# A change to a kernel

A Trainium2 kernel in Tile. Each change is traced through the code before it is run; then its result is given, and at the end why.

## The inputs

From the reference program:

~~~python
D_MODEL = 1024
BATCH = 1
SEQ = 256
DEPTH = 2
EPS = 1e-6
A_HEADS = 8
A_DHEAD = 64
A_QK = A_HEADS * 2 * A_DHEAD
A_V = A_HEADS * 2 * A_DHEAD
Q_BLOCK = 128
M_HEADS = 8
M_DQK = 64
M_DV = 128
M_QK = M_HEADS * M_DQK
M_V = M_HEADS * M_DV
CONV_K = 4
CHUNK = 64
F_BIAS_OFFSET = 3.0
D_FF = 2816
FFN_SCALE = 0.5
SPLIT_SIZES = [A_QK, A_QK, A_V, M_QK, M_QK, M_V, M_V, M_HEADS, M_HEADS, 2 * D_MODEL]
SPLIT_IDX = [int(v) for v in np.cumsum(SPLIT_SIZES)[:-1]]
C_IN = int(sum(SPLIT_SIZES))
kernel_name = "hybrid_diffattn_mlstm_macaron"
_drawn_inputs = setup_inputs
def setup_inputs(seed: int = 0) -> dict:
    key = jax.random.key(seed)
    ks = iter(jax.random.split(key, 32))
    L = DEPTH
    def nrm(shape, scale):
        return scale * jax.random.normal(next(ks), shape, jnp.float32)
    def gain(shape):
        return 1.0 + nrm(shape, 0.05)
    return {
        "x": nrm((BATCH, SEQ, D_MODEL), 1.0),
        "ffn1_norm_pre": gain((L, D_MODEL)),
        "ffn1_w_gu": nrm((L, D_MODEL, 2 * D_FF), D_MODEL ** -0.5),
        "ffn1_w_down": nrm((L, D_FF, D_MODEL), D_FF ** -0.5),
        "ffn1_norm_post": gain((L, D_MODEL)),
        "mix_norm_pre": gain((L, D_MODEL)),
        "w_in": nrm((L, D_MODEL, C_IN), D_MODEL ** -0.5),
        "attn_lam_q1": nrm((L, A_DHEAD), 0.1),
        "attn_lam_k1": nrm((L, A_DHEAD), 0.1),
        "attn_lam_q2": nrm((L, A_DHEAD), 0.1),
        "attn_lam_k2": nrm((L, A_DHEAD), 0.1),
        "attn_norm_w": gain((L, 2 * A_DHEAD)),
        "conv_w": nrm((L, CONV_K, 2 * M_QK), CONV_K ** -0.5),
        "conv_b": nrm((L, 2 * M_QK), 0.02),
        "igate_b": nrm((L, M_HEADS), 0.1),
        "fgate_b": F_BIAS_OFFSET + nrm((L, M_HEADS), 0.5),
        "mlstm_norm_w": gain((L, M_HEADS, M_DV)),
        "w_proj_a": nrm((L, A_V, D_MODEL), A_V ** -0.5),
        "w_proj_m": nrm((L, M_V, D_MODEL), M_V ** -0.5),
        "gate_b": nrm((L, 2 * D_MODEL), 0.01),
        "w_out": nrm((L, D_MODEL, D_MODEL), D_MODEL ** -0.5),
        "mix_norm_post": gain((L, D_MODEL)),
        "ffn2_norm_pre": gain((L, D_MODEL)),
        "ffn2_w_gu": nrm((L, D_MODEL, 2 * D_FF), D_MODEL ** -0.5),
        "ffn2_w_down": nrm((L, D_FF, D_MODEL), D_FF ** -0.5),
        "ffn2_norm_post": gain((L, D_MODEL)),
    }
def setup_inputs(seed=0):
    import zlib
    import numpy as np
    out = dict(_drawn_inputs(seed))
    spreads = {}
    factors = {'attn_lam_q2': 3.45, 'conv_b': 3.218, 'igate_b': 64.0, 'gate_b': 8.0}
    for name, (base, spread) in spreads.items():
        noise = np.random.default_rng([zlib.crc32(name.encode()), seed]).standard_normal(out[name].shape)
        drawn = base * np.exp(spread * noise) if base else spread * noise
        out[name] = __import__('jax').numpy.asarray(drawn.astype(out[name].dtype))
    for name, factor in factors.items():
        out[name] = (out[name] * factor).astype(out[name].dtype)
    return out
~~~

## The kernel

This version passes the check below. Parts that the changes do not touch are left out, as marked.

~~~python
import heapq
import math
from contextlib import ExitStack
import concourse.bass as bass
import concourse.tile as tile
from concourse import mybir
from concourse.masks import make_identity
from concourse._compat import with_exitstack
F32 = mybir.dt.float32
F32R = mybir.dt.float32r
BF16 = mybir.dt.bfloat16
AF = mybir.ActivationFunctionType
ALU = mybir.AluOpType
AX = mybir.AxisListType
P = 128
D = 1024
KD = D // P
T = 2
FF = 2816
FC = 256
NCH = FF // FC
H = 8
EPS = 1e-6
NEG = -1e30
RAW_BUFS = 5
W_BUFS = 8
MM_NS = 216
TR_NS = 107
WARM0 = 5
WARM1 = 4
AHEAD = 4
# ... lines 32 to 38 stand in the diff
WAIT_XT1 = 2700
WAIT_XT2 = 0
WAIT_MT = 2500
WAIT_HIDDEN = 3200
WAIT_TURN = 5500
WAIT_GATE0 = 2500
WAIT_GATE1 = 9000
WAIT_GATE2 = 7000
WAIT_PROB0 = 3700
WAIT_PROB = 4500
WAIT_PROBT = 2500
WAIT_YA = 4000
WAIT_CONV = 1500
WAIT_NUM = 3200
WAIT_YM = 3800
ATT_AT0 = 0
ATT_AT1 = 600
ATT_STEP0 = 7200
ATT_STEP1 = 7200
REC_AT0 = 1500
REC_AT1 = 500
REC_STEP0 = 7000
REC_STEP1 = 7000
COLS = 49
class WeightStream:
    def __init__(self, nc, raw, hi, lo):
        self.nc, self.raw_pool, self.hi, self.lo = nc, raw, hi, lo
        self.items, self.index, self.left, self.raws, self.done = [], {}, [], {}, {}
        self.loads, self.needs, self.paces = [], [], []
        self.loaded = self.split = self.retired = self.free = 0
        self.last = 0
        self.free = RAW_BUFS
    def _load(self, src, dims, pool=None):
        self.loads.append((src, dims, pool))
        return len(self.loads) - 1
    def _item(self, key, dims, uses, before, after=None, pace=PACE):
        if key is not None:
            self.index[key] = len(self.items)
        self.items.append((dims, before, after))
# ... lines 78 to 124 stand in the diff
        return flat.rearrange(f"p ({' '.join(names)}) -> p {' '.join(names)}", **dict(zip(names, dims)))
    def load_to(self, n):
        while self.loaded < min(n, len(self.loads)):
            i = self.loaded
            src, dims, pool = self.loads[i]
            if pool is None:
# ... lines 131 to 138 stand in the diff
            self.loaded += 1
    def split_parts(self, parts):
        nc = self.nc
        i = self.split
        dims, before, after = self.items[i]
        m = math.prod(dims)
        self.load_to(self.needs[i])
        raw = before()
        if raw is not None:
            hi = self.hi.tile([P, D], F32R, tag="whi", name=f"whi{i}")
            lo = self.lo.tile([P, D], F32R, tag="wlo", name=f"wlo{i}")
            for at in range(0, m, m // parts):
                c = slice(at, at + m // parts)
                nc.scalar.copy(hi[:, c], raw[:, c])
# ... lines 153 to 158 stand in the diff
        self.split += 1
        self.load_to(self.needs[i] + LOADS_AHEAD)
    def split_to(self, n):
        while self.split < min(n, len(self.items)):
            for _ in self.split_parts(1):
                pass
    def tick(self, now):
        while self.retired < self.split and self.left[self.retired] <= 0:
            self.retired += 1
        if self.split < min(self.retired + W_BUFS, len(self.items)) and now >= self.last + self.paces[self.split]:
            self.split_to(self.split + 1)
            self.last = now
    def get(self, key, used):
        i = self.index[key]
        self.split_to(i + 1)
        self.left[i] -= used
        return self.done[i]
class Flow:
    def __init__(self, weights):
        self.now, self.heap, self.count, self.weights = 0, [], 0, weights
    def spawn(self, gen, wait=0):
        task = [False]
        self._push(wait, gen, task)
        return task
    def _push(self, wait, gen, task):
        heapq.heappush(self.heap, (self.now + wait, self.count, gen, task))
        self.count += 1
    def step(self):
        ready, _, gen, task = heapq.heappop(self.heap)
        self.now = max(self.now, ready)
        try:
            cost, wait = next(gen)
        except StopIteration:
            task[0] = True
            return
        self.now += cost
        self._push(wait, gen, task)
    def ran(self, n):
        self.now += MM_NS * n
        while self.heap and self.heap[0][0] <= self.now:
            self.step()
        self.weights.tick(self.now)
    def need(self, *tasks):
        while not all(t[0] for t in tasks):
            self.step()
@with_exitstack
def kernel_body(ctx: ExitStack, tc: tile.TileContext, I, out):
    nc = tc.nc
    x_in = I["x"]
    L = I["w_in"].shape[0]
    ctx.enter_context(tc.manual_schedule(engines={mybir.EngineType.PE}))
    const = ctx.enter_context(tc.tile_pool(name="const", bufs=1))
    big = ctx.enter_context(tc.tile_pool(name="big", bufs=13))
    xtp = ctx.enter_context(tc.tile_pool(name="xtp", bufs=1))
    raw_pool = ctx.enter_context(tc.tile_pool(name="raw", bufs=RAW_BUFS))
    hi_pool = ctx.enter_context(tc.tile_pool(name="whi", bufs=W_BUFS))
    lo_pool = ctx.enter_context(tc.tile_pool(name="wlo", bufs=W_BUFS))
    w4 = ctx.enter_context(tc.tile_pool(name="w4", bufs=4))
    wb = ctx.enter_context(tc.tile_pool(name="wb", bufs=2))
    w2 = ctx.enter_context(tc.tile_pool(name="w2", bufs=4))
    w1 = ctx.enter_context(tc.tile_pool(name="w1", bufs=6))
    sm = ctx.enter_context(tc.tile_pool(name="sm", bufs=3))
    acc = ctx.enter_context(tc.tile_pool(name="acc", bufs=4, space=bass.MemoryType.PSUM))
    mm = ctx.enter_context(tc.tile_pool(name="mm", bufs=2, space=bass.MemoryType.PSUM))
    tr = ctx.enter_context(tc.tile_pool(name="tr", bufs=2, space=bass.MemoryType.PSUM))
# ... lines 224 to 251 stand in the diff
    GLM, GLA = [("gl", 2), ("gl", 3)], [("gl", 0), ("gl", 1)]
    SHAPES = {"va": (4, 256), "vg": (3, 272)}
    def add_chunk(l, c):
        w = I["w_in"][l].rearrange("(k p) c -> p k c", p=P)
        nk, n = SHAPES.get(c[0], (2, 512))
        for k in range(0, KD, nk):
            kk = min(nk, KD - k)
            ks = slice(k, k + kk)
            if c[0] == "vg":
                src = [(w[:, ks, 2304:2560], (slice(None), slice(0, 256))),
                       (w[:, ks, 6144:6160], (slice(None), slice(256, 272)))]
            else:
                at = 2048 if c[0] == "va" else C0[c[0]] + 512 * c[1]
                src = [(w[:, ks, at:at + n], ())]
            W.add((l, "in", c, k // nk), src, (kk, n))
    def add_proj(l, n):
        for k in range(KD):
            W.add((l, n, k), [(I[n][l, k * P:(k + 1) * P, :], ())], (D,))
    for l in range(L):
        add_ffn(l, 1)
        for c in CHUNKS + GLM:
            add_chunk(l, c)
        add_proj(l, "w_proj_a")
        for c in GLA:
            add_chunk(l, c)
        add_proj(l, "w_proj_m")
        add_proj(l, "w_out")
        add_ffn(l, 2)
    x = const.tile([P, T, D], F32, name="x")
    first_row = const.tile([KD, P], F32, name="first_row")
    def x_half(t, hh):
        s = slice(512 * hh, 512 * hh + 512)
        nc.sync.dma_start(out=x[:, t, s], in_=x_in[0, t * P:(t + 1) * P, s])
    nc.scalar.dma_start(out=first_row, in_=I["ffn1_norm_pre"][0].rearrange("(k p) -> k p", p=P))
    x_half(0, 0)
    idle = w1.tile([P, 384], F32, tag="w1", name="idle")
    nc.vector.memset(idle, 0.0)
    W.load_to(2)
    x_half(1, 0)
    x_half(0, 1)
    W.load_to(3)
    x_half(1, 1)
    W.load_to(5)
    ident = const.tile([P, P], F32, name="ident")
    make_identity(nc, ident)
    nhalf = const.tile([P, 16], F32, name="nhalf")
    nc.gpsimd.memset(nhalf, -0.5)
    qmask = const.tile([P, P], F32, name="qmask")
    nc.gpsimd.memset(qmask, 0.0)
    nc.gpsimd.affine_select(out=qmask, in_=qmask, compare_op=ALU.is_ge, fill=NEG, base=0,
                            pattern=[[-1, P]], channel_multiplier=1)
    smask = const.tile([P, P], F32, name="smask")
    nc.gpsimd.memset(smask, 0.0)
    nc.gpsimd.affine_select(out=smask, in_=smask, compare_op=ALU.is_ge, fill=NEG, base=0,
                            pattern=[[1, P]], channel_multiplier=-1)
    econst = const.tile([P, 16], F32, name="econst")
    nc.gpsimd.memset(econst, math.e)
    ones_h = const.tile([H, 256], F32, name="ones_h")
    nc.gpsimd.memset(ones_h, 1.0)
    sel = const.tile([32 + H, H], F32R, name="sel")
    cols = const.tile([P, L * COLS], F32, name="cols")
    lamn = const.tile([P, L], F32, name="lamn")
    gbias = const.tile([P, L, 2 * H], F32, name="gbias")
    def small_operands():
        nc.vector.tensor_tensor(sel, ident[0:32 + H, 0:H], ident[0:32 + H, 32:32 + H], op=ALU.add)
        rows = w1.tile([L * COLS, P], F32, tag="w1", name="rows")
        lamv = [w1.tile([P, 4, 64], F32, tag="w1", name=f"lamv{l}") for l in range(L)]
        for l in range(L):
# ... lines 320 to 326 left out
            for j, n in enumerate(("attn_lam_q1", "attn_lam_k1", "attn_lam_q2", "attn_lam_k2")):
# ... lines 328 to 330 left out
        nc.tensor.transpose(out=pc[:, :L * COLS], in_=rows, identity=ident[:L * COLS, :L * COLS])
        nc.vector.tensor_copy(cols, pc[:, :L * COLS])
        for l in range(L):
# ... lines 334 to 344 left out
            nc.vector.scalar_tensor_tensor(lamn[:, l:l + 1], ex[:, 1:2], -lam_init, ex[:, 0:1],
                                           op0=ALU.add, op1=ALU.subtract)
        yield 107, 0
    def row(ap, nm, after):
        b = wb.tile([P, D], F32, tag="wb", name=nm)
        nc.gpsimd.tensor_copy(b[:, 0:1], after)
        nc.sync.dma_start(out=b, in_=ap.partition_broadcast(P))
        return b
    def split_out(dst_h, dst_l, src, ns):
        nc.scalar.copy(dst_h, src)
        yield 0, 250 + ns
        nc.vector.tensor_tensor(dst_l, src, dst_h.bitcast(F32), op=ALU.subtract)
    def columns_split_out(dst_h, dst_l, src, w, nm):
        s = w2.tile([P, 4, P], F32, tag="w2", name=nm)
        nc.vector.tensor_tensor(s, src, w.unsqueeze(2).broadcast_to([P, 4, P]), op=ALU.mult)
        yield 0, 800
        yield from split_out(dst_h, dst_l, s, 480)
    def scaled_split_out(dst_h, dst_l, src, w):
        nc.scalar.activation(dst_h, src, AF.Copy, scale=w)
        yield 0, 800
        nc.vector.scalar_tensor_tensor(dst_l, src, w, dst_h.bitcast(F32), op0=ALU.mult, op1=ALU.subtract)
    def new_xT(t, nm):
        return tuple(xtp.tile([P, KD, P], F32R, tag=f"xT{p}{t}", name=f"{nm}{p}{t}") for p in "hl")
    def transposes(src, g, nm):
        pt = tr.tile([P, 4, P], F32, tag="tr", name=f"{nm}p{g}")
        for j in range(4):
            k = 4 * g + j
            nc.tensor.transpose(out=pt[:, j, :], in_=src[:, k * P:(k + 1) * P], identity=ident)
        return pt
    def transposed(src, xT, nm):
        pts = []
        for g in range(2):
            pts.append(transposes(src, g, nm))
            yield 4 * TR_NS, 200 + WAIT_XT2
            nc.scalar.copy(xT[0][:, 4 * g:4 * g + 4, :], pts[g])
        for g in range(2):
            yield 0, 400
            hi = xT[0][:, 4 * g:4 * g + 4, :]
            nc.vector.tensor_tensor(xT[1][:, 4 * g:4 * g + 4, :], pts[g], hi.bitcast(F32), op=ALU.subtract)
    def squares(src, scale, nm, halves):
        ss = sm.tile([P, 2], F32, tag="ss", name=f"{nm}_ss")
        for hh in halves:
            junk = w2.tile([P, 512], BF16, tag="junk", name=f"{nm}_j{hh}", bufs=2)
            nc.scalar.activation(junk, src[:, 512 * hh:512 * hh + 512], AF.Square, scale=scale,
                                 accum_out=ss[:, hh:hh + 1])
        return ss
    def rsqrt(dst, ss, eps, nm):
        v = sm.tile([P, 1], F32, tag="rv", name=f"{nm}_v")
        nc.gpsimd.tensor_scalar(v, ss[:, 0:1], ss[:, 1:2], eps, op0=ALU.add, op1=ALU.add)
# ... lines 394 to 397 left out
    class Sublayer:
# ... lines 399 to 403 left out
        def begin(self):
            self.post = self.pre = None
            if self.pre_row is not None:
                self.rt = sm.tile([P, T], F32, tag="rt", name=f"{self.nm}rt", bufs=2)
                self.xT, self.tasks, self.rests = [None] * T, [None] * T, [[True]] * T
        def load(self, after):
            self.post = row(self.post_row, f"{self.nm}post", after)
            if self.pre_row is not None:
                self.pre = row(self.pre_row, f"{self.nm}pre", after)
        def prepare(self, t):
            self.yw = w4.tile([P, D], F32, tag="w4", name=f"{self.nm}yw{t}")
# ... lines 415 to 420 left out
        def finish(self, t):
# ... lines 422 to 425 left out
            def update(s):
                nc.vector.scalar_tensor_tensor(x[:, t, s], yw[:, s], r, x[:, t, s], op0=ALU.mult, op1=ALU.add)
            if self.pre is None:
# ... lines 429 to 432 left out
            xw = w4.tile([P, D], F32, tag="w4", name=f"{self.nm}xw{t}")
            xT = new_xT(t, f"{self.nm}xT")
            def task():
                yield 0, WAIT_RMS
                for s in hs:
                    update(s)
                    nc.vector.tensor_tensor(xw[:, s], x[:, t, s], self.pre[:, s], op=ALU.mult)
                yield 0, WAIT_XT1 if t else WAIT_XT
                if t == 1:
                    W.tick(W.last + PACE)
                yield from transposed(xw, xT, f"{self.nm}xT{t}")
                inverse_rms(t, self.rt, f"{self.nm}n{t}")
            self.xT[t] = xT
            self.tasks[t] = self.rests[t] = flow.spawn(task())
            W.last = flow.now + HOLD
    def mm3(ps, s, w, first, last):
        sh, sl = s
        wh, wl = w
        nc.tensor.matmul(ps, lhsT=sh, rhs=wh, start=first, stop=False)
        flow.ran(1)
        nc.tensor.matmul(ps, lhsT=sh, rhs=wl, start=False, stop=False)
        flow.ran(1)
        nc.tensor.matmul(ps, lhsT=sl, rhs=wh, start=False, stop=last)
        flow.ran(1)
    def new_y(nm):
        return [acc.tile([P, 512], F32, tag="acc", name=f"{nm}_{hh}") for hh in range(2)]
    def dense(y, s, w, first, last, halves=(0, 1)):
        for hh in halves:
            c = slice(512 * hh, 512 * hh + 512)
            mm3(y[hh], s, (w[0][:, c], w[1][:, c]), first, last)
    def dense_tail(ys, n, ks, operand, weights, prepare, half, finish):
        for t in range(T):
            prepare(t)
            for hh in range(2):
                for k in ks:
                    dense(ys[t], operand(t, k), weights(k, 512), k == 0, k == n - 1, (hh,))
                half(t, ys[t][hh], hh)
            finish(t)
    def turns(c, ahead):
        all_k, head, rest = range(KD), range(ahead), range(ahead, KD)
        if c == 0:
            return [(0, 0, all_k), (0, 1, head), (1, 0, all_k)] if ahead else [(0, 0, all_k), (1, 0, all_k)]
        return [(0, 0, rest if c == 1 else all_k), (1, 0, all_k)]
    def new_ps(nm, ks):
        pool, tag = (mm, "mm") if len(ks) == KD else (acc, "acc")
        return pool.tile([P, 512], F32, tag=tag, name=nm)
    def ffn(l, n, sub_in, so):
        hT = {}
        tasks = {}
        def hidden(c, t, ps, rt):
            sg = w1.tile([P, FC], F32, tag="w1", name=f"sg{l}{n}_{c}_{t}")
            nc.scalar.activation(sg, ps[:, 0:FC], AF.Silu, scale=rt)
            yield 0, 600
            hh = w1.tile([P, FC], F32, tag="w1", name=f"hh{l}{n}_{c}_{t}")
            nc.vector.scalar_tensor_tensor(hh, ps[:, FC:], rt, sg, op0=ALU.mult, op1=ALU.mult)
            yield 0, WAIT_HIDDEN
            pt = tr.tile([P, 2, P], F32, tag="tr", name=f"hp{l}{n}_{c}_{t}")
            for j in range(2):
                nc.tensor.transpose(out=pt[:, j, :], in_=hh[:, j * P:(j + 1) * P], identity=ident)
            yield 2 * TR_NS, 200
            yield from split_out(hT[c][0][:, t], hT[c][1][:, t], pt, 264)
        pss = {}
        S = {}
        def new_hT(c):
            pair = big.tile([P, 2, T, 2, P], F32R, tag="big", name=f"hT{l}{n}_{c}")
            hT[c] = [pair[:, p] for p in range(2)]
        def sums():
            (h0, l0), (h1, l1) = sub_in.xT
            f = [w4.tile([P, KD, P], F32, tag="w4", name=f"xf{l}{n}_{t}") for t in range(T)]
            for t, (h, lo) in enumerate(sub_in.xT):
                nc.vector.tensor_tensor(f[t], h.bitcast(F32), lo.bitcast(F32), op=ALU.add)
                yield 0, 2500
            a = {(t, i): f[t].rearrange("p (k i) q -> p i k q", i=2)[:, i] for t in range(T) for i in range(2)}
            raw = {}
            for name, x0, y0, op in (("s1", a[1, 0], a[1, 1], ALU.add), ("s2", "s1", a[0, 0], ALU.subtract),
                                     ("s3", a[0, 0], a[1, 0], ALU.subtract), ("s4", a[0, 1], "s2", ALU.subtract)):
                raw[name] = w2.tile([P, 4, P], F32, tag="w2", name=f"{name}{l}{n}")
                nc.vector.tensor_tensor(raw[name], raw.get(x0, x0) if isinstance(x0, str) else x0,
                                        raw[y0] if isinstance(y0, str) else y0, op=op)
                yield 0, 1500
            for name in ("s1", "s2", "s3", "s4"):
                S[name] = big.tile([P, 2, 4, P], F32R, tag="big", name=f"S{name}{l}{n}")
                yield from split_out(S[name][:, 0], S[name][:, 1], raw[name], 500)
                yield 0, 1500
        def two_chunks(c):
            flow.need(summed)
            key = (l, n, "gu", c)
            x = {f"a{t + 1}{i + 1}": [[sub_in.xT[t][p][:, 2 * k + i, :] for k in range(4)] for p in range(2)]
                 for t in range(T) for i in range(2)}
            for name in S:
                x[name] = [[S[name][:, p, k, :] for k in range(4)] for p in range(2)]
            def product(a, b):
                ps = mm.tile([P, 512], F32, tag="mm", name=f"{a}{l}{n}_{c}")
                for k in range(4):
                    m, h = divmod(k, 2)
                    w = [z[:, h, :] for z in W.get((key, b, m), 512)]
                    mm3(ps, (x[a][0][k], x[a][1][k]), w, k == 0, k == 3)
                return ps
            def room(nm):
                return w2.tile([P, 512], F32, tag="w2", name=f"{nm}{l}{n}_{c}")
            def ready(cc, t, ps):
                if cc not in hT:
                    new_hT(cc)
                tasks[cc, t] = flow.spawn(hidden(cc, t, ps, sub_in.rt[:, t:t + 1]))
            def add(out, ps, other):
                nc.vector.tensor_tensor(out, ps, other, op=ALU.add)
            c11, u2, u3, c22 = (room(nm) for nm in ("c11", "u2", "u3", "c22"))
            nc.scalar.copy(c11, product("a11", "11"))
            add(u2, product("s2", "t2"), c11)
            add(c11, product("a12", "21"), c11)
            ready(c, 0, c11)
            add(u3, product("s3", "t3"), u2)
            p5 = product("s1", "t1")
            add(c22, p5, u3)
            ready(c + 1, 1, c22)
            add(u2, p5, u2)
            add(u3, product("a22", "t4"), u3)
            ready(c, 1, u3)
            add(u2, product("s4", "22"), u2)
            ready(c + 1, 0, u2)
        def gu(c, t, ks):
            flow.need(sub_in.tasks[t])
            xh, xl = sub_in.xT[t]
            if ks[0] == 0:
                pss[c, t] = new_ps(f"gu{l}{n}_{c}_{t}", ks)
            for k in ks:
                w = [p[:, k % 2].rearrange("p g f -> p (g f)") for p in W.get((l, n, "gu", c, k // 2), 2 * FC)]
                mm3(pss[c, t], (xh[:, k, :], xl[:, k, :]), w, k == 0, k == KD - 1)
            if ks[-1] == KD - 1:
                flow.need(sub_in.rests[t])
                if t == 0:
                    new_hT(c)
                tasks[c, t] = flow.spawn(hidden(c, t, pss.pop((c, t)), sub_in.rt[:, t:t + 1]))
        def operand(t, k):
            c, j = divmod(k, 2)
            flow.need(tasks[c, t])
# ... lines 569 to 585 stand in the diff
                        dense(ys[t], operand(t, k), weights(k, D), k == 0, False)
            if c == 0:
                ys = [new_y(f"y{l}{n}_{t}") for t in range(T)]
            if c == 3:
                so.load(hT[2][0][:, 0, 0, 0:1].bitcast(F32))
        dense_tail(ys, 2 * NCH, range(2 * NCH - 4, 2 * NCH), operand, weights, so.prepare,
                   lambda t, y, hh: so.half(t, y, hh, 1.0 / 16.0), so.finish)
    def mix(l, sub_in, so):
        cb = l * COLS
        rt = sub_in.rt
        rq = sm.tile([P, T], F32, tag="rq", name=f"rq{l}", bufs=2)
        rh = sm.tile([P, T], F32, tag="rh", name=f"rh{l}", bufs=2)
        pss = {}
        def columns(c, t, ks, handle):
            nk, n = SHAPES.get(c[0], (2, 512))
            flow.need(sub_in.tasks[t])
            xh, xl = sub_in.xT[t]
            if ks[0] == 0:
                pss[c, t] = new_ps(f"in{l}_{c[0]}{c[1]}_{t}", ks)
            for k in ks:
                w = [p[:, k % nk] for p in W.get((l, "in", c, k // nk), n)]
                mm3(pss[c, t][:, :n], (xh[:, k, :], xl[:, k, :]), w, k == 0, k == KD - 1)
            if ks[-1] == KD - 1:
                flow.need(sub_in.rests[t])
                if c == CHUNKS[0]:
                    nc.vector.tensor_scalar_mul(rq[:, t:t + 1], rt[:, t:t + 1], 0.125)
                    nc.vector.tensor_scalar_mul(rh[:, t:t + 1], rt[:, t:t + 1], 0.5)
                handle(t, pss.pop((c, t)))
        def chunk(c, handle):
            at = (CHUNKS + GLM + GLA).index(c)
            for t, i, ks in turns(at, sub_in.ahead):
                columns(CHUNKS[at + i] if i else c, t, ks, handle)
        def proj(n, sT, tasks):
            ys = [new_y(f"{n}{l}_{t}") for t in range(T)]
            def operand(t, k):
                flow.need(*tasks[t])
                return sT(t, k)
            def weights(k, used):
                return W.get((l, n, k), used)
            for t in range(T):
                for k in range(KD // 2):
                    dense(ys[t], operand(t, k), weights(k, D), k == 0, False)
            return ys, KD, range(KD // 2, KD), operand, weights
        qT, kT, v, qk, mv, hm, mo = ({} for _ in range(7))
        yaT, ymT = {}, {}
        joins = {}
        pairs = [False] * (H // 2)
        tasks = {}
        def to_T(dst, scale, g, nm):
            dst[g] = bt(f"{nm}T{l}_{g}").rearrange("p (h q) -> p h q", h=4)
            def turn(t, ps):
                s = w2.tile([P, 512], F32, tag="w2", name=f"{nm}{l}_{g}_{t}")
                nc.scalar.activation(s, ps, AF.Copy, scale=scale[:, t:t + 1])
                yield 0, WAIT_TURN
                pt = tr.tile([P, 4, P], F32, tag="tr", name=f"{nm}p{l}_{g}_{t}")
                for j in range(4):
                    nc.tensor.transpose(out=pt[:, j, :], in_=s[:, j * P:(j + 1) * P], identity=ident)
                yield 4 * TR_NS, 200
                nc.vector.tensor_copy(dst[g][:, :, t * P:(t + 1) * P], pt)
            def handle(t, ps):
                tasks[nm, g, t] = flow.spawn(turn(t, ps))
# ... lines 647 to 652 left out
        def gates():
# ... lines 654 to 657 left out
            na, e, d, s, s2, a, b, lf = (s16(n) for n in ("na", "ge", "gd", "gs", "gs2", "ga", "gb", "glf"))
# ... lines 659 to 665 left out
            nc.vector.tensor_tensor(s2, s, s, op=ALU.mult)
            nc.vector.tensor_scalar_mul(a, s2, 1.0 / 15.0)
            for n in (13, 11, 9, 7, 5, 3):
                yield 0, 300
                nc.vector.scalar_tensor_tensor(b, a, 1.0 / n, s2, op0=ALU.add, op1=ALU.mult)
                a, b = b, a
            nc.vector.scalar_tensor_tensor(b, a, 1.0, s, op0=ALU.add, op1=ALU.mult)
            nc.vector.tensor_scalar_min(na, fg, 0.0)
            nc.vector.scalar_tensor_tensor(lf, b, -2.0, na, op0=ALU.mult, op1=ALU.add)
# ... lines 675 to 684 left out
            nc.vector.tensor_tensor_scan(F, ones_h, gT[:, 256:], 0.0, op0=ALU.mult, op1=ALU.add)
            nc.vector.tensor_tensor(g, gT[:, 0:256], F, op=ALU.subtract)
            yield 0, 600
            nc.vector.tensor_tensor_scan(M, g, g, 0.0, op0=ALU.max, op1=ALU.max)
            nc.vector.tensor_tensor(m, F, M, op=ALU.add)
            for dst, src in ((slice(0, 256), slice(0, 256)), (slice(256, 384), slice(128, 256))):
                nc.vector.tensor_scalar_mul(nMh[:, dst], M[:, src], -1.0)
                nc.vector.scalar_tensor_tensor(nMl[:, dst], M[:, src], -1.0, nMh[:, dst].bitcast(F32),
                                               op0=ALU.mult, op1=ALU.subtract)
# ... lines 694 to 705 left out
        def v0(half):
            def handle(t, ps):
                dst = v[0][:, t, 2 * half:2 * half + 2, :].rearrange("p h d -> p (h d)")
                nc.scalar.activation(dst, ps[:, 0:256], AF.Copy, scale=rt[:, t:t + 1])
                if half:
                    nc.vector.scalar_tensor_tensor(gsb[:, t, :], ps[:, 256:272], rt[:, t:t + 1], gbias[:, l, :],
                                                   op0=ALU.mult, op1=ALU.add)
# ... lines 713 to 715 left out
        def group_norm(src, g, mul, eps, nm):
            sq = w4.tile([P, T, 4, P], F32, tag="w4", name=f"{nm}sq{l}_{g}")
            yield 0, 200
            nc.scalar.activation(sq, src, AF.Square)
# ... lines 720 to 722 left out
            nc.vector.tensor_scalar(ss, ss, mul, eps, op0=ALU.mult, op1=ALU.add)
# ... lines 724 to 726 left out
            nc.vector.tensor_tensor(src, src, r.rearrange("p (t h) -> p t h", t=T).unsqueeze(3).broadcast_to([P, T, 4, P]),
                                    op=ALU.mult)
        def join(key, n, then, wait):
            joins[key] = joins.get(key, 0) + 1
            if joins[key] == n:
                tasks[key] = flow.spawn(then, wait)
        def attend(h, o):
# ... lines 734 to 742 left out
            sums = sm.tile([P, T, 2], F32, tag="sums", name=f"sums{nm}")
# ... lines 744 to 747 left out
            def maxima(mp):
                dg = S[mp][:, P:3 * P].rearrange("p (b k) -> p b k", b=2)
                nc.vector.tensor_tensor(dg, dg, qmask.unsqueeze(1).broadcast_to([P, 2, P]), op=ALU.add)
                nc.vector.tensor_reduce(nmx[:, 1, mp:mp + 1], d1[mp], axis=AX.X, op=ALU.max, negate=True)
                nc.vector.tensor_reduce(nmx[:, 0, mp:mp + 1], d0[mp], axis=AX.X, op=ALU.max, negate=True)
            def exps(mp):
                nc.scalar.activation(p1[:, mp, :], d1[mp], AF.Exp, bias=nmx[:, 1, mp:mp + 1],
                                     accum_out=sums[:, 1, mp:mp + 1])
                nc.scalar.activation(p0[:, mp, :], d0[mp], AF.Exp, bias=nmx[:, 0, mp:mp + 1],
                                     accum_out=sums[:, 0, mp:mp + 1])
# ... lines 758 to 769 left out
            nc.vector.reciprocal(rec, sums)
            ratio = sm.tile([P, T], F32, tag="ratio", name=f"ratio{nm}")
            nc.vector.scalar_tensor_tensor(ratio, sums[:, :, 0], lamn[:, l:l + 1], rec[:, :, 1],
                                           op0=ALU.mult, op1=ALU.mult)
            a = w1.tile([P, 3, P], F32, tag="w1", name=f"a{nm}")
            nc.vector.scalar_tensor_tensor(a[:, 0, :], p0[:, 1, :], ratio[:, 0:1], p0[:, 0, :],
                                           op0=ALU.mult, op1=ALU.add)
            nc.vector.scalar_tensor_tensor(a[:, 1:3, :].rearrange("p b k -> p (b k)"), p1[:, 1, :],
                                           ratio[:, 1:2], p1[:, 0, :], op0=ALU.mult, op1=ALU.add)
# ... lines 779 to 804 left out
        def conv(c, base):
            s = w4.tile([P, T, 512], F32, tag="w4", name=f"{c[0]}{l}")
            def turn():
                for jp in range(2):
# ... lines 809 to 824 left out
                    for n in (2, 1, 0):
                        yield 0, 800
                        for j in range(2):
                            o = 3 - n
                            nc.vector.scalar_tensor_tensor(ys[j][:, o:], pt[:, j, :T * P - o], w[j][n], ys[j][:, o:],
                                                           op0=ALU.mult, op1=ALU.add)
# ... lines 831 to 835 left out
                    for j in range(2):
                        nc.vector.scalar_tensor_tensor(qk[jp][:, base // 2 + j, :], th[:, j, :], 1.0, ys[j],
                                                       op0=ALU.add, op1=ALU.mult)
            def handle(t, ps):
                nc.scalar.activation(s[:, t, :], ps, AF.Copy, scale=rt[:, t:t + 1])
                if t == 1:
                    tasks[c[0]] = flow.spawn(turn(), WAIT_CONV)
# ... lines 843 to 850 left out
        def recur(i):
# ... lines 852 to 859 left out
            for cols_out, src, dst in ((slice(0, 256), slice(0, P), slice(0, 2 * P)),
                                       (slice(256, 384), slice(P, 2 * P), slice(P, 2 * P))):
                for j in range(2):
                    r = slice(64 * j, 64 * j + 64)
                    nc.tensor.matmul(Ss[j][:, cols_out], lhsT=qk[g][r, 2 + i % 2, src], rhs=qk[g][r, i % 2, dst],
                                     start=True, stop=True)
            yield 1100, 200
            for j in range(2):
                A, h = As[j], 2 * i + j
                dg = A.rearrange("p (a b) -> p a b", a=2)[:, :, 0:P]
                nc.vector.tensor_tensor(dg, dg, smask.unsqueeze(1).broadcast_to([P, 2, P]), op=ALU.add)
# ... lines 871 to 877 left out
                flow.spawn(recurred(h, ps), WAIT_NUM)
            pairs[i] = True
        def recurred(h, ps):
# ... lines 881 to 889 left out
            dn = sm.tile([P, T], F32, tag="dn", name=f"dn{nm}")
            nc.vector.tensor_tensor(dn, num[:, :, P], em[:, :, h], op=ALU.max)
            nc.vector.scalar_tensor_tensor(dn, num[:, :, P], -1.0, dn, op0=ALU.mult, op1=ALU.max)
            rc = sm.tile([P, T], F32, tag="rc", name=f"rc{nm}")
            nc.vector.reciprocal(rc, dn)
# ... lines 895 to 899 left out
        def normed(g):
            yield from group_norm(hm[g], g, 4.0 / P, 4.0 * EPS, "hn")
            join(("ym", g), 2, gated(g), 200)
        def gated(g):
            hs = hm[g].rearrange("p t h v -> p t (h v)")
            ms = mo[g].rearrange("p t h v -> p t (h v)")
            nc.vector.scalar_tensor_tensor(hs, ms, 1.0, hs, op0=ALU.add, op1=ALU.mult)
# ... lines 907 to 915 left out
        def to_mo(g):
            mo[g] = bt(f"mo{l}_{g}").rearrange("p (t h v) -> p t h v", t=T, h=4)
            def handle(t, ps):
                nc.scalar.activation(mo[g][:, t].rearrange("p h d -> p (h d)"), ps, AF.Tanh, scale=rh[:, t:t + 1])
                if t == 1:
                    join(("ym", g), 2, gated(g), 1000)
            return handle
        def spread(first, heads, start, step):
            for i, h in enumerate(heads):
                flow.spawn(first(h), start + step * i)
        def need_joined(key):
            while key not in tasks:
                flow.step()
            flow.need(tasks[key])
        chunk(("q", 0), to_T(qT, rq, 0, "q"))
        so.load(rt[:, 0:1])
# ... lines 932 to 935 left out
        tasks["gates"] = flow.spawn(gates(), WAIT_GATE0)
        o0 = w4.tile([P, T, 4, P], F32, tag="w4", name=f"o{l}_0")
# ... lines 938 to 943 left out
        o1 = w4.tile([P, T, 4, P], F32, tag="w4", name=f"o{l}_1")
# ... lines 945 to 948 left out
        flow.need(tasks["gates"], tasks["mq"], tasks["mk"])
# ... lines 950 to 966 left out
        def to_gate(i):
            s = slice(512 * (i % 2), 512 * (i % 2) + 512)
            def gate(t, ps):
                z = w2.tile([P, 512], F32, tag="w2", name=f"gz{l}_{i}_{t}")
                nc.vector.scalar_tensor_tensor(z, ps, rt[:, t:t + 1], gb[i], op0=ALU.mult, op1=ALU.add)
                yield 0, 1000
                if i < 2:
                    nc.scalar.activation(z, z, AF.Tanh, scale=0.5)
                    yield 0, 800
                    nc.vector.scalar_tensor_tensor(ma[t][:, s], z, 1.0, ma[t][:, s], op0=ALU.add, op1=ALU.mult)
# ... lines 977 to 980 left out
            def handle(t, ps):
                tasks["gate", i, t] = flow.spawn(gate(t, ps))
# ... lines 983 to 994 left out
        flow.need(tasks["gate", 1, 0])
        mT, merged, u = [None] * T, [[None], [None]], {}
        def u_tile(t):
            u[t] = w4.tile([P, D], F32, tag="w4", name=f"mu{l}_{t}")
        def merge(t, y, hh):
            s = slice(512 * hh, 512 * hh + 512)
            nc.vector.scalar_tensor_tensor(u[t][:, s], gm[t][:, s], 1.0, y, op0=ALU.add, op1=ALU.mult)
            nc.vector.tensor_tensor(u[t][:, s], u[t][:, s], ma[t][:, s], op=ALU.add)
        def merge_done(t):
            mT[t] = new_xT(t, f"mT{l}")
            merged[t][0] = flow.spawn(transposed(u[t], mT[t], f"mT{l}_{t}"), WAIT_MT)
# ... lines 1006 to 1011 left out
    order = [(l, n) for l in range(L) for n in range(3)]
    subs = []
    for i, (l, n) in enumerate(order):
        after = order[i + 1] if i + 1 < len(order) else None
        subs.append(Sublayer(i, I[norms[n][1]][l], I[norms[after[1]][0]][after[0]] if after else None))
    sub = Sublayer(-1, None, I["ffn1_norm_pre"][0])
    sub.begin()
    first_cols = const.tile([P, KD], F32, name="first_cols")
# ... lines 1020 to 1022 left out
    def first_split(t, g, n=2):
# ... lines 1024 to 1030 left out
        for m, ks in ms:
            yield from split_out(sub.xT[t][0][:, ks, :], sub.xT[t][1][:, ks, :], m, 0)
            yield
    def first_square(t, hh):
# ... lines 1035 to 1039 left out
        if hh == 1:
            rsqrt(sub.rt[:, t:t + 1], first_ss[t], EPS, f"n0{t}")
    def run(gen):
        for _ in gen:
            pass
    def first_chunk(gu):
        W.last = 10 ** 9
        gu(0, 0, range(0, 3))
        first_T(1, 0)
        run(first_split(1, 0))
        gu(0, 0, range(3, 4))
        run(W.split_parts(1))
        first_square(0, 0)
        gu(0, 1, range(0, 2))
# ... lines 1054 to 1056 left out
        gu(0, 1, range(2, 4))
# ... lines 1058 to 1060 left out
        gu(0, 0, range(4, 6))
        run(W.split_parts(1))
        gu(0, 1, range(4, 6))
        run(W.split_parts(1))
        first_square(1, 1)
        W.last = flow.now - PACE
        gu(0, 0, range(6, 8))
        gu(0, 1, range(6, 8))
    for t in range(T):
        sub.xT[t] = new_xT(t, "x0T")
    def keep_busy(n):
        pi = tr.tile([P, 512], F32, tag="tr", name=f"idle{n}")
        for _ in range(n):
            nc.tensor.matmul(pi[:, 0:P], lhsT=idle[:, 0:P], rhs=idle[:, P:2 * P], start=True, stop=True)
    with tc.manual_schedule(engines={mybir.EngineType.Activation, mybir.EngineType.DVE}):
# ... lines 1076 to 1078 left out
        nc.tensor.transpose(out=pc[:, :KD], in_=first_row, identity=ident[:KD, :KD])
        nc.vector.tensor_copy(first_cols, pc[:, :KD])
# ... lines 1081 to 1084 left out
        w = W.split_parts(2)
        next(w)
        next(stages)
        for _ in range(3):
# ... lines 1089 to 1091 left out
        run(W.split_parts(2))
    sub.tasks = sub.rests = [[True]] * T
    sub.first_chunk = first_chunk
    flow.spawn(small_operands(), 60000)
    for i, (l, n) in enumerate(order):
        so = subs[i]
        so.begin()
        if n == 1:
            mix(l, sub, so)
        else:
            ffn(l, 1 if n == 0 else 2, sub, so)
        sub = so
# ... lines 1104 to 1126 left out
~~~

## The check

Each version is built for the chip and then run in the instruction-level simulator with its race detector on. The run must end, and the outputs must be finite and agree with the reference within bounds. A version can fail by a data race, a semaphore race, a deadlock, NaN or inf, wrong values, a read of memory that it has not written, or a refusal by the build. The simulator fills memory that was never written with NaN and refuses most reads of bytes that still belong to an earlier tile. Tile gives a tile its slot at its first write; tiles of one tag take their slots in the order in which the code first writes them, while other ready work may be reordered; a deadlock over slots is found when the kernel is built. The race detector takes semaphore waits and drains, with what follows from them, as order. Queue order serves between TensorE's matmuls and transposes, except in the row-tile case below; on another engine it does not order a compute instruction's write after an earlier compute instruction's read, whatever the distance. It also counts as data races, when nothing orders them, two engines on one PSUM bank and 32-partition quadrant, reads included; two matmuls from different row tiles of one tiling mode into one bank and quadrant; and two Pool instructions in which different Q7 cores both read or both write the same 16 partitions, the cores being counted from each operand's start partition. A wait on an engine's compute instruction covers its earlier compute instructions. Most reads of SBUF or PSUM bytes last written under another tensor's name are refused, padding included.

## Change 1, to the kernel above

~~~diff
--- before.py
+++ after.py
@@ -32,7 +32,9 @@
 PACE = 3600
 PACE_B = 1300
 LOADS_AHEAD = 8
-BLOCKS = (2, 6)
+BLOCKS0 = (6,)
+BLOCKS = (3, 7)
+PACE_A = 2300
 HOLD = 4700
 WAIT_RMS = 1600
 WAIT_XT = 1700
@@ -78,47 +80,46 @@
         self.left.append(uses * math.prod(dims) if key is not None else 0)
         self.needs.append(len(self.loads))
         self.paces.append(pace)
-    def add(self, key, src, dims):
+    def add(self, key, src, dims, pace=PACE):
         i = self._load(src, dims)
         def before():
             self.free += 1
             return self.raws.pop(i)
-        self._item(key, dims, T, before)
+        self._item(key, dims, T, before, None, pace)
     def add_blocks(self, key, b, pools):
         nc = self.nc
         dims = (2, 512)
         L, R = {}, self.raws
-        sub = lambda o, x, y: nc.vector.tensor_tensor(R[o], R[x], R[y], op=ALU.subtract)
         def load(*names):
             for n in names:
                 L[n] = self._load(b[n], dims, pools.get(n[0]))
-        def keep(n):
-            return lambda: R[L[n]]
-        load(("11", 0), ("11", 1))
+        def sub(o, x, y, m):
+            def do():
+                if (o, m) not in L:
+                    L[o, m] = (key, o, m)
+                    pool, tag = pools[o]
+                    R[L[o, m]] = pool.tile([P, D], F32, tag=tag, name=f"{o}{m}")
+                nc.vector.tensor_tensor(R[L[o, m]], R[L[x, m]], R[L[y, m]], op=ALU.subtract)
+            return do
         for m in range(2):
-            self._item((key, "11", m), dims, 1, keep(("11", m)), None, PACE_B)
-        for m in range(2):
-            load(("12", m), ("22", m))
-            def prep(m=m):
-                sub(L["11", m], L["12", m], L["11", m])
-                L["t2", m] = (key, m)
-                pool, tag = pools["t2"]
-                R[L["t2", m]] = pool.tile([P, D], F32, tag=tag, name=f"t2{m}")
-                sub(L["t2", m], L["22", m], L["11", m])
-                sub(L["12", m], L["22", m], L["12", m])
-            self._item(None, dims, 0, prep, None, PACE_B)
-        for m in range(2):
-            self._item((key, "t2", m), dims, 1, keep(("t2", m)), None, PACE_B)
-        load(("21", 0), ("21", 1))
-        for m in range(2):
-            def done(m=m):
-                sub(L["t2", m], L["21", m], L["t2", m])
-                R.pop(L["21", m])
-                self.free += 1
-            self._item((key, "21", m), dims, 1, keep(("21", m)), done, PACE_B)
-        for n, r in (("t3", "12"), ("t1", "11"), ("t4", "t2"), ("22", "22")):
-            for m in range(2):
-                self._item((key, n, m), dims, 1, keep((r, m)), lambda r=r, m=m: R.pop(L[r, m]), PACE_B)
+            load(("12", m), ("22", m), ("11", m))
+            for o, x, y in (("t3", "22", "12"), ("12", "12", "11"), ("t2", "22", "12")):
+                self._item(None, dims, 0, sub(o, x, y, m), None, PACE_B)
+        def rest():
+            for n, r in (("11", "11"), ("t2", "t2"), ("21", "21"), ("t3", "t3"), ("t1", "12"), ("t4", "t2"), ("22", "22")):
+                for m in range(2):
+                    if n == "21":
+                        load(("21", m))
+                    def before(r=r, m=m):
+                        return R[L[r, m]]
+                    def after(n=n, r=r, m=m):
+                        if n == "21":
+                            sub("t2", "21", "t2", m)()
+                            self.free += 1
+                        if n != "t2":
+                            R.pop(L[r, m])
+                    self._item((key, n, m), dims, 1, before, after, PACE_B)
+        return rest
     def _view(self, tile, dims):
         names = "abc"[: len(dims)]
         flat = tile[:, :math.prod(dims)]
@@ -131,8 +132,11 @@
                 if self.free == 0:
                     return
                 self.free -= 1
+            gated = pool is not None
             pool, tag = pool or (self.raw_pool, "raw")
             self.raws[i] = pool.tile([P, D], F32, tag=tag, name=f"raw{i}")
+            if gated:
+                self.nc.gpsimd.tensor_copy(self.raws[i][:, 0:1], self.gate)
             dst = self._view(self.raws[i], dims)
             for s, part in src:
                 self.nc.sync.dma_start(out=dst[(slice(None),) + part], in_=s)
@@ -153,6 +157,7 @@
                 yield
                 nc.vector.tensor_tensor(lo[:, c], raw[:, c], hi[:, c].bitcast(F32), op=ALU.subtract)
                 yield
+            self.gate = hi[:, 0:1].bitcast(F32)
             self.done[i] = (self._view(hi, dims), self._view(lo, dims))
         if after is not None:
             after()
@@ -224,28 +229,31 @@
     def bt(nm, dt=F32, n=D):
         return big.tile([P, n], dt, tag="big", name=nm)
     W = WeightStream(nc, raw_pool, hi_pool, lo_pool)
-    block_pools = {"11": (big, "big"), "22": (big, "big"), "12": (w4, "w4"), "t2": (w4, "w4")}
+    block_pools = {"11": (big, "big"), "22": (big, "big"), "12": (big, "big"), "t2": (w4, "w4"), "t3": (w4, "w4")}
     flow = Flow(W)
     def add_ffn(l, n):
         gu, dn = I[f"ffn{n}_w_gu"][l], I[f"ffn{n}_w_down"][l]
         guv = gu.rearrange("(k p) (g f) -> p k g f", p=P, g=2)
+        at = BLOCKS0 if (l, n) == (0, 1) else BLOCKS
+        rest = None
         for c in range(NCH):
-            if c in BLOCKS:
+            if c + 1 in at:
                 blocks = {}
                 for i in range(2):
                     for j in range(2):
                         for m in range(2):
                             blocks[f"{i + 1}{j + 1}", m] = [
-                                (guv[:, 4 * m + 2 * h + i, :, (c + j) * FC:(c + j + 1) * FC],
-                                 (h,)) for h in range(2)]
-                W.add_blocks((l, n, "gu", c), blocks, block_pools)
-            elif c - 1 not in BLOCKS:
+                                (guv[:, 4 * m + 2 * h + i, :, (c + 1 + j) * FC:(c + 2 + j) * FC], (h,)) for h in range(2)]
+                rest = W.add_blocks((l, n, "gu", c + 1), blocks, block_pools)
+            if c in at:
+                rest()
+            elif c - 1 not in at:
                 for kp in range(KD // 2):
                     src = [(guv[:, 2 * kp + j, :, c * FC:(c + 1) * FC], (j,)) for j in range(2)]
-                    W.add((l, n, "gu", c, kp), src, (2, 2, FC))
+                    W.add((l, n, "gu", c, kp), src, (2, 2, FC), PACE_A if c + 1 in at else PACE)
             for k in range(2 * c - 2, 2 * c if c < NCH - 1 else 2 * NCH):
                 if k >= 0:
-                    W.add((l, n, "dn", k), [(dn[k * P:(k + 1) * P, :], ())], (D,))
+                    W.add((l, n, "dn", k), [(dn[k * P:(k + 1) * P, :], ())], (D,), PACE_A if c + 1 in at else PACE)
     C0 = dict(q=0, k=1024, v=2048, mq=3072, mk=3584, mv=4096, mo=5120, gate=6144, gl=6160)
     CHUNKS = [("q", 0), ("k", 0), ("va", 0), ("vg", 0), ("q", 1), ("k", 1), ("v", 1), ("mq", 0), ("mk", 0),
               ("mv", 0), ("mv", 1), ("mo", 0), ("mo", 1)]
@@ -569,17 +577,18 @@
             return hT[c][0][:, t, j, :], hT[c][1][:, t, j, :]
         def weights(k, used):
             return W.get((l, n, "dn", k), used)
+        at = BLOCKS0 if (l, n) == (0, 1) else BLOCKS
         for c in range(NCH):
             if c == 0 and sub_in.first_chunk is not None:
                 with tc.manual_schedule(engines={mybir.EngineType.Activation, mybir.EngineType.DVE}):
                     sub_in.first_chunk(gu)
-            elif c in BLOCKS:
+            elif c in at:
                 two_chunks(c)
-            elif c - 1 not in BLOCKS:
+            elif c - 1 not in at:
                 for t, i, ks in turns(c, sub_in.ahead):
                     gu(c + i, t, ks)
-            if c == 0:
-                summed = flow.spawn(sums(), 6000)
+            if c == at[0] - 3:
+                summed = flow.spawn(sums(), 9000)
             if 1 <= c < NCH - 1:
                 for k in (2 * c - 2, 2 * c - 1):
                     for t in range(T):
~~~

### Trace

1. The diff, hunk by hunk.
- Constants: `BLOCKS0 = (6,)`, `BLOCKS = (3, 7)`, `PACE_A = 2300`.
- `add` takes a pace. `add_blocks` loads "12", "22", "11" first, queues three DVE subtractions per m as keyless items, and returns `rest`, which queues the 14 split items.
- `load_to`: a pooled load gets a GpSimd `tensor_copy` of one column from `self.gate` before its DMAs.
- `split_parts`: `self.gate` becomes column 0 of the latest `whi` tile.
- `block_pools`: "12" moves from `w4` to `big`; "t3" is new in `w4`.
- `add_ffn`: `add_blocks` runs one chunk early (`c + 1 in at`), `rest()` at `c in at`.
- `ffn`: uses `at`; `sums()` is spawned at `c == at[0] - 3`.

2. Is the algebra kept? "t3" = B22 − B12, as the old `sub(12, 22, 12)`. "12" becomes B12 − B11, which is t1, and `("t1", "12")` reads it. "t2" = B22 − t1, as before. After the "21" split, t2 becomes B21 − t2, read by `("t4", "t2")`. The two "t2" items are split before the "21" items, so the split sees the old value. "11" is no longer overwritten. The item order 11, t2, 21, t3, t1, t4, 22 equals the order of `product` calls. The values match.

3. Chunk coverage. For `(3, 7)`: `two_chunks` at 3 and 7 covers 3, 4, 7, 8; plain chunks are 0, 1, 2, 5, 6, 9, 10 in both `add_ffn` and `ffn`. Column slice at c = 2: `(3 + j) * FC`, chunks 3 and 4. For `(6,)`: 6 and 7 are blocked, `add_blocks` runs at c = 5, `sums()` at c = 3. For `(3, 7)` it is spawned at c = 0. `summed` is bound before `flow.need(summed)` in both cases.

4. Can `R[L[x, m]]` be missing when a subtraction is traced? `split_parts` calls `load_to(self.needs[i])` first. An earlier unpooled load stops it only at `free == 0`; all earlier `add` items have been split and returned their count, so no load that the subtraction needs is stopped. `pools.get(n[0])` for "21" is None, so it takes a raw slot and `after` returns it. The closure `sub(...)` binds o, x, y, m as arguments. This closes.

5. The gate copy. Source is an SBUF `whi` column viewed as F32, destination an SBUF `big` column, both 128 partitions from partition 0, so each Q7 core stays on its own 16. The same form stands in `row`, and Tile tracks the write before the DMA. `self.gate` is set by the first split, long before the first pooled load at chunk 5. The gate tile was written by `nc.scalar.copy(hi[:, c], raw[:, c])`. The read delays release of that `whi` slot until the copy has run, and the copy needs a free `big` slot.

6. `w4` (4 slots) during a block. `yw` tiles are made only in `prepare`. Held across the block: t3_0, t2_0, t3_1, t2_1, exactly 4. `sums()` needs 2 more for `f[t]`, released after the `raw[name]` operations that read them. In FFN (0,1) `f` comes at chunk 3 to 4 and t3_0 near chunk 5. In the others, `f` is spawned at the end of chunk 0 with wait 9000; a chunk with its down products is 48 + 24 matmuls, about 15,500 by `MM_NS`. The subtraction items follow the 10 items of chunks 0 and 1 and are reached by `tick` during chunk 1. Even if t3_0 precedes `f[1]`, the fourth block tile comes five items later at 1300 each, and the `f` readers depend on nothing from the blocks. For the second block, t3 and t4 of block 3 are split inside `two_chunks(3)`, before chunk 6's items. No cycle is shown here.

7. `big` (13 slots): what lives for the whole FFN? The four `S` tiles are read by every `two_chunks`. A block now takes six `big` tiles (12, 22, 11 for two m); before it took four. hT tiles: hT[c] lives at least until its down products, traced in trip c + 1 for c up to 8. That gives 4 + 6 = 10, leaving 3 for hT and for overlap of two blocks.

8. First block, FFN (0,2), c = 3. Held: S ×4, block ×6. "11" m0 and m1 are freed at the first two `rest` splits, which `tick` reaches up to 8 items early. hT[2] is live through trip 3; hT[3] and hT[4] are made by `ready`. At most 4 + 6 + 2 before the "11" splits, then 4 + 4 + 3 = 11. It fits. FFN (0,1) has the same count. Leftovers of `mix` are dead once `w_out` begins.

9. When are the second block's loads traced? Let n be the load count after ("21", 1) of block 3. Then: dn4, dn5, dn6, dn7 (n+4), gu5 ×4 (n+8), dn8, dn9 (n+10), block 7's six loads (n+11 to n+16). Items t3, t1, t4, 22 of block 3 have `needs` = n, so `load_to(n + 8)` stops at or before gu5's last load; no pooled load is reached. The first pooled load needs `needs + 8 ≥ n + 11`, the split of dn6, and also dn9 loaded: with 5 raw slots, loads run 5 past the last split item, so dn9 (n+10) loads after the split of gu5 kp0 (n+5). By then all block 3 items, including "22" m1, are split, so those six tiles are released by earlier ACT and DVE work. The blocks do not overlap.

10. Which hT tiles are live then? gu5 kp0 is item 19 counting block 3's "11" m0 as 1 (14 + 4 + 1). `tick` splits it when `retired` ≥ item 12 by the window of 8, at the earliest around the "t4" product of `two_chunks(3)`. After kp0 the limit is n+13, after kp3 n+16, so the six arrive over four splits: kp3 is item 22, needing retirement through item 14. Live then: S ×4, six loads, hT[2] (until dn4, dn5 and the copies of `so.load`), hT[3], hT[4]: 13 of 13. hT[2] is freed by down products of trip 3, which use items 15 and 16, already split, and the `so.load` copies after them. hT[5] is first written after trip 4's products of hT[3]. The count reaches the limit and does not pass it.

11. Later: during trip 6, S ×4, six, hT[5], hT[6] give 12. In `two_chunks(7)`, hT[7] arrives after the "11" splits: 4 + 4 + 3. Slot order within the tag is partly unprinted; the printed count holds. The SP queue is protected, since the DMA follows the gate copy.

12. Weighing. The values are preserved and no unordered access appears. The tight places are `big` at 13 of 13 and `w4` at 4 of 4. The riskiest new access is the gate copy, which needs a `big` slot while holding a `whi` slot; the `if self.free == 0: return` limit keeps it behind block 3's last split. A slot deadlock at build is the leading remaining risk. The forecast is a pass.

Verdict before the run: it passes the check (chance of passing: 66 in 100).

### Result

The version deadlocked.

~~~text
DeadlockException: Deadlock detected!
Tile xf02_1_4832 (needed by I-4852, InstTensorTensor from kernel.py::511) is waiting for a slot of tag 'w4' of pool 'w4' (bufs=4); all of that tag's slots are held by t20_4840, t30_4806, t31_4849, xf02_0_4831.
Tile raw182_5027 (needed by I-5028, InstDMACopy from kernel.py::142) is waiting for a slot of tag 'raw' of pool 'raw' (bufs=5); all of that tag's slots are held by raw177_4888, raw178_4897, raw179_4918, raw180_4925, raw181_4950.
If the tiles on a line above must be live at the same time, raise bufs= for their tag or give some of them another tag.
  line 1132, in kernel: with _tile.TileContext(nc) as tc:
~~~

## Trying a fix

Line one of the message names `w4`, four slots: `t20`, `t30`, `t31` and `xf02_0` hold them while `xf02_1` needs one. Step 6 assumed that only `t30` could precede the second `f`. The new spawn waits 9000, and `sums()` waits 2500 more between its two writes, while block items follow 1300 apart. The numbers give the order t30, xf0, t20, t31, xf1. The t tiles end with splits for `two_chunks(3)`, whose `whi` slots come from matmuls; its matmuls with S need both f tiles. The raw line (raw182) is likely a consequence. Both f must be written before `t20`. That is item 12 counted from 0, so `tick` needs `retired` at 5, at least 18 matmuls, 3888, past the spawn. Changing the spawn's wait fixes every FFN at once.

~~~diff
--- before.py
+++ after.py
@@ -589,5 +589,5 @@
                     gu(c + i, t, ks)
             if c == at[0] - 3:
-                summed = flow.spawn(sums(), 9000)
+                summed = flow.spawn(sums())
             if 1 <= c < NCH - 1:
                 for k in (2 * c - 2, 2 * c - 1):
~~~

With no wait, `f[1]` is traced about 2500 after the spawn, before 3888, so at most t30 precedes both f tiles. Then t30, t20 and the two f tiles fill `w4`, and t31 and t21 take the f slots after s3 and s4, which need nothing from the block. The S tiles now enter `big` earlier, beside hT0 or hT1 and six block tiles: 12 or 13 of 13. That tightness, and the gate copy, could expose a second deadlock. Chance of passing: 66 in 100.

The patched version passed the check.

The run confirms that tracing the `f` tiles sooner clears the slot cycle, with the other parts of the change kept; it did not run on a chip. The patch cures the fault but gives up the delayed `sums()`, earlier than the old 6000, and rests on pacing. "at least 18 matmuls, 3888" is false: `get` lowers `left` before its three matmuls, so 16, or 3456, where `sub_in.ahead`, set in left-out lines, is 4. "Both f must be written before `t20`" is stricter than needed: `t30`, `t20` and both f tiles fit in four slots, so both f need only come before `t31`. The sentence about `whi` slots and matmuls with S holds for `t20`, but not for `t30` and `t31`: by then the `t3` splits can have slots from products that need no S. They wait because `whi` tiles are first written in code order, and the split of `t2` for m = 1 comes before them; it reads `t21`, whose first write in `w4` comes after `xf02_1`'s. In "12 or 13 of 13", four S tiles, six block tiles and one hT tile make 11; with two hT tiles they make 12.

## Why change 1 failed

The rule, which the message itself gives, is that tiles of one tag that must be live together may not exceed `bufs`. The kernel before the change also put four block tiles in `w4`, two "12" and two "t2", queued at the same chunk 2, but spawned `sums()` at chunk 0 with wait 6000; likely the shorter wait let both `f` tiles be written before a third block tile.

On a chip. The build stops while the instructions are being ordered, so no program exists and nothing reaches a chip.

The trace in hindsight. Step 6 visited the place and closed it wrongly: "Even if t3_0 precedes `f[1]`, the fourth block tile comes five items later". It tested four block tiles; three suffice, since `f[0]` already holds a slot. It placed the block items "during chunk 1", where the 9000 wait ends too, and did not run `tick` to order the two. Step 1 passed over the raised wait, 6000 to 9000. With the wait at 9000, t2_0 and t3_1, adjacent `w4` tiles one `PACE_B` of 1300 apart, fit in the 2500 between `f[0]` and `f[1]`. "The `f` readers depend on nothing from the blocks" overlooked that they depend on `f[1]` getting a slot. Step 12's "`w4` at 4 of 4" was really a demand of up to 6. Step 10's "`retired` ≥ item 12" is off by one: item 19 may be split once item 11 has retired, as its own count of 14 for item 22 shows; the deadlock does not turn on it. The `big` count of 13 is not contradicted: the patched version keeps those lines and passes.

To carry over. When a change moves long-lived tiles of a tag, or delays a group that shares the tag with them, add them to every short-lived group of the same tag that must be live together, here both `f` tiles, and run the pacing by hand to see whether they can overlap. The test is whether the group's last tile still finds a slot.
